# Moving the value-row PSUM copies of the retention mixer from the Vector engine to the Scalar engine, with one weight split reordered

A Trainium2 kernel in raw Bass, reviewed for correctness before it was run.

## The reference

~~~python
import jax, jax.numpy as jnp
from jax import lax
import numpy as np
D_MODEL = 1024
BATCH = 1
SEQ = 256
DEPTH = 2
DEC_BATCH = 8
DEC_SEQ = 1
PAST_LEN = 2048
PAGE_SIZE = 128
POOL_WIDTH = D_MODEL // 2
POOL_WINDOWS = (2, 4, 8, 16)
POOL_GROUPS = len(POOL_WINDOWS)
POOL_GROUP_DIM = POOL_WIDTH // POOL_GROUPS
POOL_BUF = max(POOL_WINDOWS) - 1
RET_HEADS = 8
RET_HEAD_DIM = 64
RET_WIDTH = RET_HEADS * RET_HEAD_DIM
RET_CHUNK = 128
ROPE_THETA = 10000.0
MIX_WIDTH = POOL_WIDTH + RET_WIDTH
IN_WIDTH = POOL_WIDTH + 4 * RET_WIDTH
D_FF = 2816
N_EXPERTS = 8
TOP_K = 2
D_FF_EXPERT = 1408
N_DENSE = (DEPTH + 1) // 2
N_MOE = DEPTH // 2
PLE_DIM = 256
NORM_EPS = 1e-6
kernel_name = "hymba_pool_retention_moe_step"
def rmsnorm(x, g):
    xf = x.astype(jnp.float32)
    y = xf * lax.rsqrt(jnp.mean(xf * xf, axis=-1, keepdims=True) + NORM_EPS)
    return (y * g.astype(jnp.float32)).astype(x.dtype)
def rope(x, pos):
    half = RET_HEAD_DIM // 2
    inv = ROPE_THETA ** (-jnp.arange(half, dtype=jnp.float32) / half)
    ang = pos.astype(jnp.float32)[:, None] * inv[None, :]
    cos = jnp.cos(ang)[None, :, None, :]
    sin = jnp.sin(ang)[None, :, None, :]
    xf = x.astype(jnp.float32)
    x1, x2 = xf[..., :half], xf[..., half:]
    return jnp.concatenate([x1 * cos - x2 * sin, x1 * sin + x2 * cos], axis=-1)
def pool_mixer(u, buf, pos0, w_pool, scale):
    B, L, _ = u.shape
    xp = jnp.concatenate([buf.astype(u.dtype), u], axis=1)
    c = jnp.cumsum(xp.astype(jnp.float32), axis=1)
    c = jnp.pad(c, ((0, 0), (1, 0), (0, 0)))
    end = c[:, POOL_BUF + 1:POOL_BUF + 1 + L]
    pos = pos0 + jnp.arange(L)
    means = []
    for g, w in enumerate(POOL_WINDOWS):
        sl = slice(g * POOL_GROUP_DIM, (g + 1) * POOL_GROUP_DIM)
        s = end[:, :, sl] - c[:, POOL_BUF + 1 - w:POOL_BUF + 1 - w + L, sl]
        cnt = jnp.minimum(pos + 1, w).astype(jnp.float32)[None, :, None]
        means.append(s / cnt)
    mean = jnp.concatenate(means, axis=-1)
    d = (mean - u.astype(jnp.float32)).reshape(B, L, POOL_GROUPS, POOL_GROUP_DIM)
    y = jnp.einsum('blgc,gcd->blgd', d, w_pool.astype(jnp.float32)).reshape(B, L, POOL_WIDTH)
    y = y * scale.astype(jnp.float32)
    return y, xp[:, -POOL_BUF:]
def retention(q, k, v, S0):
    B, L, H, D = q.shape
    C = RET_CHUNK if L % RET_CHUNK == 0 else L
    n = L // C
    log_g = jnp.log1p(-jnp.power(2.0, -5.0 - jnp.arange(H, dtype=jnp.float32)))
    idx = jnp.arange(C, dtype=jnp.float32)
    rel = idx[:, None] - idx[None, :]
    dmask = jnp.where(rel >= 0, jnp.exp(log_g[:, None, None] * jnp.maximum(rel, 0.0)), 0.0)
    xi = jnp.exp(log_g[None, :] * (idx[:, None] + 1.0))
    zeta = jnp.exp(log_g[None, :] * (C - 1.0 - idx)[:, None])
    g_c = jnp.exp(log_g * C)
    def to_chunks(t):
        return t.reshape(B, n, C, H, D).swapaxes(0, 1)
    def step(S, qkv):
        qc, kc, vc = qkv
        sc = jnp.einsum('bnhd,bmhd->bhnm', qc, kc) * dmask[None]
        inner = jnp.einsum('bhnm,bmhe->bnhe', sc, vc)
        cross = jnp.einsum('bnhd,bhde->bnhe', qc, S) * xi[None, :, :, None]
        S = S * g_c[None, :, None, None] + jnp.einsum('bmhd,bmhe->bhde', kc * zeta[None, :, :, None], vc)
        return S, inner + cross
    S, o = lax.scan(step, S0.astype(jnp.float32), (to_chunks(q), to_chunks(k), to_chunks(v)))
    return o.swapaxes(0, 1).reshape(B, L, H, D), S
def mixer(hn, buf, S, pos0, w_in, w_pool, pool_scale, w_o):
    B, L, _ = hn.shape
    z = jnp.einsum('bld,de->ble', hn, w_in)
    u = z[..., :POOL_WIDTH]
    q, k, v, g = jnp.split(z[..., POOL_WIDTH:], 4, axis=-1)
    pos = pos0 + jnp.arange(L)
    q = rope(q.reshape(B, L, RET_HEADS, RET_HEAD_DIM), pos)
    k = rope(k.reshape(B, L, RET_HEADS, RET_HEAD_DIM), pos) * (RET_HEAD_DIM ** -0.5)
    v = v.reshape(B, L, RET_HEADS, RET_HEAD_DIM).astype(jnp.float32)
    o, S_new = retention(q, k, v, S)
    mu = jnp.mean(o, axis=-1, keepdims=True)
    var = jnp.mean(jnp.square(o - mu), axis=-1, keepdims=True)
    o = ((o - mu) * lax.rsqrt(var + NORM_EPS)).reshape(B, L, RET_WIDTH)
    o = o * jax.nn.silu(g.astype(jnp.float32))
    pool_out, buf_new = pool_mixer(u, buf, pos0, w_pool, pool_scale)
    mix = jnp.concatenate([pool_out, o], axis=-1).astype(hn.dtype)
    return jnp.einsum('ble,ed->bld', mix, w_o), buf_new, S_new.astype(S.dtype)
def swiglu(x, wg, wu, wd):
    h = jax.nn.silu(jnp.einsum('bld,df->blf', x, wg)) * jnp.einsum('bld,df->blf', x, wu)
    return jnp.einsum('blf,fd->bld', h, wd)
def moe(x, w_router, wg, wu, wd):
    logits = jnp.einsum('bld,de->ble', x.astype(jnp.float32), w_router.astype(jnp.float32))
    vals, idx = lax.top_k(logits, TOP_K)
    wts = jax.nn.softmax(vals, axis=-1)
    gates = jnp.sum(jax.nn.one_hot(idx, N_EXPERTS, dtype=jnp.float32) * wts[..., None], axis=-2)
    y = jnp.zeros(x.shape, jnp.float32)
    for e in range(N_EXPERTS):
        y = y + gates[..., e:e + 1] * swiglu(x, wg[e], wu[e], wd[e]).astype(jnp.float32)
    return y.astype(x.dtype)
def layer(i, h, p_l, buf, S, pos0, norm1, w_in, w_pool, pool_scale, w_o, norm2,
          ffn_w_gate, ffn_w_up, ffn_w_down, moe_router, moe_w_gate, moe_w_up, moe_w_down,
          w_ple, w_ple_gate):
    mix, buf_new, S_new = mixer(rmsnorm(h, norm1[i]), buf, S, pos0, w_in[i], w_pool[i], pool_scale[i], w_o[i])
    h = h + mix
    hn = rmsnorm(h, norm2[i])
    j = i // 2
    if i % 2 == 0:
        f = swiglu(hn, ffn_w_gate[j], ffn_w_up[j], ffn_w_down[j])
    else:
        f = moe(hn, moe_router[j], moe_w_gate[j], moe_w_up[j], moe_w_down[j])
    h = h + f
    gate = jax.nn.sigmoid(jnp.einsum('bld,de->ble', h, w_ple_gate[i]).astype(jnp.float32))
    e = jnp.einsum('blp,pd->bld', p_l, w_ple[i]).astype(jnp.float32)
    h = h + (gate * e).astype(h.dtype)
    return h, buf_new, S_new
def setup_inputs(seed: int = 0) -> dict:
    key = jax.random.key(seed)
    ks = jax.random.split(key, 24)
    f32 = jnp.float32
    nrm = lambda k, s, sc: jax.random.normal(k, s, f32) * sc
    return {
        "x_prompt": nrm(ks[0], (BATCH, SEQ, D_MODEL), 1.0),
        "x_sample": nrm(ks[1], (DEC_BATCH, DEC_SEQ, D_MODEL), 1.0),
        "state_pool": nrm(ks[2], (DEPTH, DEC_BATCH, POOL_BUF, POOL_WIDTH), 1.0),
        "state_ret": nrm(ks[3], (DEPTH, DEC_BATCH, RET_HEADS, RET_HEAD_DIM, RET_HEAD_DIM), 0.5),
        "p_prompt": nrm(ks[4], (DEPTH, BATCH, SEQ, PLE_DIM), 1.0),
        "p_sample": nrm(ks[5], (DEPTH, DEC_BATCH, DEC_SEQ, PLE_DIM), 1.0),
        "norm1": 1.0 + nrm(ks[6], (DEPTH, D_MODEL), 0.05),
        "w_in": nrm(ks[7], (DEPTH, D_MODEL, IN_WIDTH), D_MODEL ** -0.5),
        "w_pool": nrm(ks[8], (DEPTH, POOL_GROUPS, POOL_GROUP_DIM, POOL_GROUP_DIM), POOL_GROUP_DIM ** -0.5),
        "pool_scale": 1.0 + nrm(ks[9], (DEPTH, POOL_WIDTH), 0.1),
        "w_o": nrm(ks[10], (DEPTH, MIX_WIDTH, D_MODEL), MIX_WIDTH ** -0.5),
        "norm2": 1.0 + nrm(ks[11], (DEPTH, D_MODEL), 0.05),
        "ffn_w_gate": nrm(ks[12], (N_DENSE, D_MODEL, D_FF), D_MODEL ** -0.5),
        "ffn_w_up": nrm(ks[13], (N_DENSE, D_MODEL, D_FF), D_MODEL ** -0.5),
        "ffn_w_down": nrm(ks[14], (N_DENSE, D_FF, D_MODEL), D_FF ** -0.5),
        "moe_router": nrm(ks[15], (N_MOE, D_MODEL, N_EXPERTS), D_MODEL ** -0.5),
        "moe_w_gate": nrm(ks[16], (N_MOE, N_EXPERTS, D_MODEL, D_FF_EXPERT), D_MODEL ** -0.5),
        "moe_w_up": nrm(ks[17], (N_MOE, N_EXPERTS, D_MODEL, D_FF_EXPERT), D_MODEL ** -0.5),
        "moe_w_down": nrm(ks[18], (N_MOE, N_EXPERTS, D_FF_EXPERT, D_MODEL), D_FF_EXPERT ** -0.5),
        "w_ple": nrm(ks[19], (DEPTH, PLE_DIM, D_MODEL), PLE_DIM ** -0.5),
        "w_ple_gate": nrm(ks[20], (DEPTH, D_MODEL, D_MODEL), D_MODEL ** -0.5),
        "final_norm": 1.0 + nrm(ks[21], (D_MODEL,), 0.05),
    }
def reference(x_prompt, x_sample, state_pool, state_ret, p_prompt, p_sample, norm1, w_in, w_pool,
              pool_scale, w_o, norm2, ffn_w_gate, ffn_w_up, ffn_w_down, moe_router, moe_w_gate,
              moe_w_up, moe_w_down, w_ple, w_ple_gate, final_norm):
    hp, hs = x_prompt, x_sample
    Bp = x_prompt.shape[0]
    pool_p, ret_p, pool_s, ret_s = [], [], [], []
    for i in range(DEPTH):
        buf0 = jnp.zeros((Bp, POOL_BUF, POOL_WIDTH), x_prompt.dtype)
        S0 = jnp.zeros((Bp, RET_HEADS, RET_HEAD_DIM, RET_HEAD_DIM), x_prompt.dtype)
        hp, bp, sp = layer(i, hp, p_prompt[i], buf0, S0, 0, norm1, w_in, w_pool, pool_scale, w_o, norm2,
                           ffn_w_gate, ffn_w_up, ffn_w_down, moe_router, moe_w_gate, moe_w_up, moe_w_down,
                           w_ple, w_ple_gate)
        hs, bs, ss = layer(i, hs, p_sample[i], state_pool[i], state_ret[i], PAST_LEN, norm1, w_in, w_pool,
                           pool_scale, w_o, norm2, ffn_w_gate, ffn_w_up, ffn_w_down, moe_router, moe_w_gate,
                           moe_w_up, moe_w_down, w_ple, w_ple_gate)
        pool_p.append(bp); ret_p.append(sp); pool_s.append(bs); ret_s.append(ss)
    y_prompt = rmsnorm(hp, final_norm)
    y_sample = rmsnorm(hs, final_norm)
    return (y_prompt, y_sample, jnp.stack(pool_p), jnp.stack(ret_p), jnp.stack(pool_s), jnp.stack(ret_s))
_drawn_inputs = setup_inputs
def setup_inputs(seed=0):
    import zlib
    import numpy as np
    out = dict(_drawn_inputs(seed))
    spreads = {}
    factors = {}
    for name, (base, spread) in spreads.items():
        noise = np.random.default_rng([zlib.crc32(name.encode()), seed]).standard_normal(out[name].shape)
        drawn = base * np.exp(spread * noise) if base else spread * noise
        out[name] = __import__('jax').numpy.asarray(drawn.astype(out[name].dtype))
    for name, factor in factors.items():
        out[name] = (out[name] * factor).astype(out[name].dtype)
    return out
~~~

## The kernel before

This version passed the check below.

Parts that the change does not touch are left out, as marked.

~~~python
from contextlib import ExitStack
import numpy as np
import concourse.bass as bass
from concourse import mybir
F32 = mybir.dt.float32
F32R = mybir.dt.float32r
I32 = mybir.dt.int32
ALU = mybir.AluOpType
ACT = mybir.ActivationFunctionType
AX_X = mybir.AxisListType.X
P = 128
D = 1024
DC = D // P
NP = 256
NS = 8
T = NP + NS
DEPTH = 2
POOL_W = 512
PC = POOL_W // P
WINDOWS = (2, 4, 8, 16)
BUF = 15
HEADS, HD = 8, 64
RC = 512 // P
FF = 2816
NE = 8
FE = 1408
PLE = 256
EPS = 1e-6
PAST = 2048
CAP = 96
CH = 128
STEPS = ((0, 512), (512, 512), (1024, 384))
PAD = 16
LANE = 32
UNIT = 2048
AHEAD = 2
LOW_COLS, HIGH_COLS = 17408, 7168
LANDINGS = 16
LOOK = 5632
CONST = {}
# ... lines 41 to 47 left out
NCONST = _at
FIRST_CONST = P + 1
# ... lines 50 to 102 left out
Z_ORDER = ((512, "q"), (1024, "k"), (1536, "v"), (0, "u"), (2048, "g"))
W_IN = [("w_in", 0, DC, at + 256 * j, 256) for at, _ in Z_ORDER for j in range(2)]
W_O = [("w_o", 0, DC, 256 * j, 256) for j in range(4)]
PLEU = [("w_ple", 0, 2, 0, D)] + [("w_ple_gate", 0, DC, 256 * j, 256) for j in range(4)]
EC = FE // P
GROUPS = (EC + 1) // 2
# ... lines 109 to 120 left out
PART, PART_CHUNKS, PART_FULL = part_units()
PART_UNITS = len(PART)
STEP_UNITS, STEP_CHUNKS, STEP_FULL = 2 * PART_UNITS, 2 * PART_CHUNKS, 2 * PART_FULL
assert FF == 2 * FE
GU_UNITS = 2 * DC
DOWN = EC
PHASES = [("gu", 0)]
# ... lines 128 to 130 left out
MOE_AT, MOE_COLS = {}, []
# ... lines 132 to 134 left out
FF_UNITS = (STEP_UNITS, len(MOE_COLS))
PLE_FULL = DC - 1 + 4
U_MIX, A_MIX, F_MIX = [0], [0], [0]
U_WO, U_FF, U_PLE, A_WO, A_FF, A_PLE, F_FF = [], [], [], [], [], [], []
# ... lines 139 to 149 left out
N_UNITS = U_MIX[DEPTH]
U_EMB = (U_PLE[0], U_FF[1] - 1)
PART_COLS = [(DC if kind != "down" else EC) * w * P for kind, _, w, _, _ in PART]
COLS, LOADS = [], []
# ... lines 154 to 183 left out
LOW_RING = ring([sum(COLS[u:u + n]) for u, n in LOADS], LOW_COLS)
HIGH_AT, HIGH_LAST = zip(*ring(COLS, HIGH_COLS, U_FF[0] + PART_UNITS + 2 * GROUPS))
LOW_AT, LANDING, LOAD_AFTER = [], [], []
# ... lines 187 to 202 left out
SPLIT_AT = split_table()
# ... lines 204 to 222 left out
CHUNK_FULL = chunk_table()
PARTS_AT = {0: 0, 1: 8, 2: 16, 3: 24, 5: 32}
SQUARES_AT = {1: 0, 3: 8, 4: 16, 6: 24}
GAIN = {0: 0, 1: 2, 3: 1}
NORM_STAGE = {(0, "norm2"): 1, (1, "norm1"): 3, (2, "norm1"): 6}
NORM_ORDER = {(0, "norm1"): 0} | {k: i + 1 for i, k in enumerate(NORM_STAGE)}
AFTER = [["norm1"], [], [], [], [], [],
# ... lines 230 to 234 left out
AMID = {8: 1, 9: 3}
ROPE_AFTER = {4: 0, 5: 1}
LAST = (["norm2"], ["tr0", "tr2", "tr4", "lg", "lt", "tr5", "rt", "pos", "tr1", "tr3", "over"])
TOKEN_ORDER = (0, 2, 4, 5, 1, 3)
LANES = {"o0": 2, "o1": 2, "S": 2, "va": RC}
SIDE, FULL = {}, {}
# ... lines 241 to 252 left out
SIDE_MOE = _at
HID_ORDER = ((0, 1, 2),) + ((2, 0, 1),) * (NE - 1)
PAIRS, STEPS_IN = NE // 2, DC // 2
VALS = NE + 2
BY_DMA = NE - 2
SPARE = T + CAP
GATHER_AFTER = {1: 0, 5: 1, 7: 2, 9: 3}
HID_AFTER = {3: (2, 0), 7: (1,)}
FIRST_GATHER_AFTER = {1: 2, 3: 3}
FIRST_RG_AFTER = 9
RG_AFTER = {1: 6, 3: 4, 5: 4}
FIRST_HID_AFTER = {2: 0, 3: 1, 4: 2}
SUM_AFTER = {11: (0, 1), 12: (2, 3), 13: (4, 5), 14: (6, 7)}
LAST_SCATTER_AFTER = {3: (0, 1), 5: (2, 3), 7: (4, 5), 9: (6, 7)}
# ... lines 267 to 270 left out
OVER_PE, OVER_DVE = 1 + EC + DC, 2 + EC + DC
def program(nc, t):
    with ExitStack() as ctx:
# ... lines 274 to 280 left out
        def sem(name):
            return ctx.enter_context(nc.semaphore(name))
# ... lines 283 to 305 left out
        v = place("v", [P, RC, T], F32, wsum_at)
        sg = place("sg", [P, RC, T])
        upad = place("upad", [P, PC, PAD + T])
        sbd = place("sbd", [P, RC, P])
        o = place("o", [P, RC, T])
        S = place("S", [P, NS, RC, HD])
        kv_at = at[0]
        vb = [place("vb0", [P, NS // 2, RC, HD], F32, ple_at), place("vb1", [P, NS // 2, RC, HD])]
        buf = place("buf", [NS * BUF, POOL_W])
        utail = place("utail", [BUF + NS, POOL_W], F32, at[0] - 4 * POOL_W)
        s2 = place("s2", [P, RC, HD])
        vs2 = place("vs2", [64, RC, HD])
        qm = place("qm", [P, NS, RC, 2])
        vsm, qkp, qkv = (place(n, [P, RC, NS]) for n in ("vsm", "qkp", "qkv"))
        warm = place("warm", [1, 1])
        wpool = place("wpool", [P, PC, P])
        pin = place("pin", [P, 2, T])
        mix_at = at[0]
        mh = place("mh", [P, DC, T], F32R)
        ml = place("ml", [P, DC, T], F32R)
        assert at[0] <= 229344, at[0]
        kz = place("kz", [P, 2, 512], F32, mix_at)
        vrow = place("vrow", [P, 2, RC, 2, HD], F32, mix_at + 4096)
        sc = place("sc", [P, 2, RC, CH], F32, mix_at + 4096 + 4096)
        qxi = place("qxi", [P, RC, CH], F32, mix_at + 4096 + 4096 + 4096)
        oc = place("oc", [P, RC, T], F32, mix_at + 4 * RC * T)
        osq = place("osq", [P, RC, T], F32, mix_at + 12 * RC * T)
        og = place("og", [P, RC, T], F32, arena)
        rvar = place("rvar", [P, T], F32, x_at)
        fh = place("fh", [P, EC, T], F32R, arena)
        fl = place("fl", [P, EC, T], F32R, arena + 4 * EC * T)
# ... lines 337 to 341 left out
        def moe(name, shape, dt=F32):
            x = place(name, shape, dt, cur[0])
            cur[0] += (4 * int(np.prod(shape[1:])) + 31) // 32 * 32
            return x
        xth = moe("xth", [P, 3, D], F32R)
# ... lines 347 to 387 left out
        BLK = ((0, P), (1, P), (2, NS))
        bank = [ctx.enter_context(nc.psum_tensor(f"bank{i}", [P, 512], F32)) for i in range(8)]
# ... lines 390 to 396 left out
        acc_full, acc_free = sem("acc_full"), sem("acc_free")
        side_full, side_free = sem("side_full"), sem("side_free")
        part_hi, part_lo, sq_ready, ss_added = sem("part_hi"), sem("part_lo"), sem("sq_ready"), sem("ss_added")
        std_ready = sem("std_ready")
        zeroed, cosed, roped, silu_g = sem("zeroed"), sem("cosed"), sem("roped"), sem("silu_g")
        s_decayed, s_ready, qm_ready = sem("s_decayed"), sem("s_ready"), sem("qm_ready")
        qkp_ready, vsm_ready = sem("qkp_ready"), sem("vsm_ready")
# ... lines 404 to 409 left out
        dm_ready, sig_ready, routed, rowstd = sem("dm_ready"), sem("sig_ready"), sem("routed"), sem("rowstd")
        xt_hi, y_ready, trow_in = sem("xt_hi"), sem("y_ready"), sem("trow_in")
        pick_ready, rgv_ready, rg_full, rg_ready = sem("pick_ready"), sem("rgv_ready"), sem("rg_full"), sem("rg_ready")
        ga_full, xe_hi, xe_lo = sem("ga_full"), sem("xe_hi"), sem("xe_lo")
        sgate_ready, hid_ready = sem("sgate_ready"), sem("hid_ready")
        tr_full, hh_ready, hl_ready = sem("tr_full"), sem("hh_ready"), sem("hl_ready")
        y_hi, y_lo, pickt_ready, sc_full, h_added = sem("y_hi"), sem("y_lo"), sem("pickt_ready"), sem("sc_full"), sem("h_added")
        over_ready = sem("over_ready")
        o_landed = [sem("o_landed0"), sem("o_landed1")]
        o_mean, o_std, o_norm = sem("o_mean"), sem("o_std"), sem("o_norm")
        o_used, o_silu, o_done, o_scaled = sem("o_used"), sem("o_silu"), sem("o_done"), sem("o_scaled")
        xt_out, xg_in, rows_ready = sem("xt_out"), [sem("xg_in0"), sem("xg_in1")], sem("rows_ready")
        sum_clear, sum_added, sum_in = sem("sum_clear"), sem("sum_added"), sem("sum_in")
        swapped, v_out, vb_in = [sem("swapped0"), sem("swapped1")], sem("v_out"), [sem("vb_in0"), sem("vb_in1")]
        kv_ready, sbd_ready = sem("kv_ready"), sem("sbd_ready")
        o_mh, o_ml = sem("o_mh"), sem("o_ml")
        dve_step, pool_step = sem("dve_step"), sem("pool_step")
        def C(name, rows=P):
            a, n = CONST[name]
            return const[0:rows, a:a + n]
        ident, mean = C("ident"), C("mean")
        decay = C("decay").rearrange("p (a c n) -> p a c n", a=2, c=RC)
        xi = C("xi").rearrange("p (c n) -> p c n", c=RC)
        wsel = C("wsel", NS * BUF).rearrange("p (g b) -> p g b", g=PC)
        def side_bank(l, name):
            if name == "over":
                return 7
            return 4 + (SIDE[l, name] - (SIDE[1, "tr0"] if l == 1 and name in LAST[1] else 0)) % 4
        def chunk_full(eng, n):
            by_unit, count = CHUNK_FULL[n]
            eng.wait_ge(unit_used if by_unit else acc_full, count)
# ... lines 441 to 462 left out
        tokens = nc.dram_tensor("tokens", [T, D], F32, kind="Internal").ap()
        summed = nc.dram_tensor("summed", [SPARE, D], F32, kind="Internal").ap()
        v_rows = nc.dram_tensor("v_rows", [2, NS, RC * HD], F32, kind="Internal").ap()
# ... lines 466 to 477 left out
        def _(sp):
            def load(u, src, n):
                i = LANDING[u]
                assert LOADS[i][0] == u
                if LOAD_AFTER[i]:
                    sp.wait_ge(unit_used, LOAD_AFTER[i])
                sp.dma_start(raw[:, LOW_AT[u]:LOW_AT[u] + n], src).then_inc(raw_landed[i % LANDINGS], 16)
            def load_rows(u, src):
                i = LANDING[u]
                assert LOADS[i][0] == u
# ... lines 488 to 490 left out
                dst = raw[:, LOW_AT[u]:LOW_AT[u] + rows // P * w].rearrange("p (k w) -> p k w", w=w)
                sp.dma_start(dst, src.rearrange("(k p) w -> p k w", p=P)).then_inc(raw_landed[i % LANDINGS], 16)
            def dense(layer, first, specs):
                for j, (name, k0, n, c0, w) in enumerate(specs):
                    load(first + j, t[name][layer][:, n * c0:n * (c0 + w)], n * w)
            def first_rows(half, landed):
# ... lines 497 to 499 left out
                src = t["w_in_rows"][half * n * P:(half + 1) * n * P, 0:w]
                sp.dma_start(dst, src.rearrange("(k p) w -> p k w", p=P)).then_inc(landed, 16)
            def feed_forward():
                for half in range(2):
# ... lines 504 to 538 left out
            with sp.If(sp.value_load(flag[0:1, 0:1], min_val=0, max_val=2 * T) > 0):
                with sp.Fori(0, NE) as e:
                    gate, up, down = (t[name][0][bass.ds(e, 1)].rearrange("a k w -> (a k) w")
                                      for name in ("moe_w_gate", "moe_w_up", "moe_w_down"))
                    for i in range(EC + DC):
                        for a, src in enumerate((gate, up) if i < EC else (down,)):
# ... lines 545 to 547 left out
                            dst = owt[:, a, 0:n * P].rearrange("p (k w) -> p k w", k=n)
                            sp.dma_start(dst, src[:, c * P:(c + 1) * P].rearrange("(k p) w -> p k w", p=P)).then_inc(o_landed[a], 16)
            dense(1, U_PLE[1] + 1 + AHEAD, PLEU[1 + AHEAD:])
            for j in range(4):
# ... lines 552 to 555 left out
        def _(pe):
# ... lines 557 to 563 left out
            def chunk(at, n, u, k, w, m, xhi, xlo, row_ready=None):
# ... lines 565 to 567 left out
                H = unit_hi(u).rearrange("p (k w) -> p k w", k=k)
                L = unit_lo(u).rearrange("p (k w) -> p k w", k=k)
# ... lines 570 to 583 left out
            def first_pair(u):
                H = unit_hi(u).rearrange("p (k w) -> p k w", k=DC)
                L = unit_lo(u).rearrange("p (k w) -> p k w", k=DC)
# ... lines 587 to 599 left out
            def two_chunks(u, n, xhi, xlo, before):
                pe.wait_ge(lo_ready, u + 1)
                H = unit_hi(u).rearrange("p (k w) -> p k w", k=DC)
                L = unit_lo(u).rearrange("p (k w) -> p k w", k=DC)
# ... lines 604 to 611 left out
            def four_chunks(u, n, before, norm, norm_after):
                for first_row, rows in ((0, 6), (6, 2)):
                    for c in range(4):
# ... lines 615 to 617 left out
                        H = unit_hi(u + c // 2).rearrange("p (k w) -> p k w", k=DC)
                        L = unit_lo(u + c // 2).rearrange("p (k w) -> p k w", k=DC)
# ... lines 620 to 666 left out
            def side_step(l, name):
# ... lines 668 to 700 left out
                elif name[:2] == "sc":
# ... lines 702 to 704 left out
                    for c in range(RC):
                        for hp in range(2):
# ... lines 707 to 709 left out
                            if c == RC - 1 and hp == 0:
                                mm.then_inc(side_full, 1)
                elif name == "win":
                    pe.wait_ge(layer_in, 64 * (l + 1))
# ... lines 714 to 716 left out
                elif name == "S":
                    pe.wait_ge(side_free, SIDE[l, "kt1"] + 1)
                    for blk in range(2):
                        for c in range(RC):
                            for a in range(2):
# ... lines 722 to 725 left out
                                if blk and c == RC - 1 and a == 0:
                                    mm.then_inc(side_full, 1)
                elif name in ("o0", "o1"):
                    blk = int(name[1])
                    pe.wait_ge(side_free, max(SIDE[l, f"sc{blk}1"], SIDE[l, f"vt{blk}"]) + 1)
                    if blk:
                        pe.wait_ge(sbd_ready, l + 1)
                        pe.wait_ge(qxi_ready, l + 1)
                    for c in range(RC):
                        for a in range(2):
                            mm = pe.matmul(b[a * HD:(a + 1) * HD, c * CH:(c + 1) * CH], vrow[:, blk, c, a, :], sc[:, a, c, :],
                                           start=True, stop=not blk)
                            if not blk and c == RC - 1 and a == 0:
                                mm.then_inc(side_full, 1)
                        if blk:
                            for a in range(2):
                                own = slice(a * HD, (a + 1) * HD)
                                mm = pe.matmul(b[own, c * CH:(c + 1) * CH], sbd[:, c, own], qxi[:, c, :], start=False, stop=True)
                                if c == RC - 1 and a == 0:
                                    mm.then_inc(side_full, 1)
                elif name[:2] == "qS":
                    mm = state_products(l, int(name[2]), b)
# ... lines 748 to 761 left out
                elif name == "va":
                    pe.wait_ge(osq_ready, RC * (l + 1))
                    for c in range(RC):
                        mm = pe.matmul(b[c * LANE:(c + 1) * LANE, 0:T], C("hvar"), osq[:, c, :], start=True, stop=True)
                        if c < RC - 1:
                            mm.then_inc(side_full, 1)
                elif name[:2] == "rb":
                    pe.wait_ge(side_free, SIDE[l, "va"] + 1)
# ... lines 770 to 796 left out
                elif name == "over":
                    pe.wait_ge(over_ready, 1)
                    mm = pe.matmul(b[0:1, 0:1], over1[:, :], C("valid")[:, 0:1], start=True, stop=True)
                mm.then_inc(side_full, 1)
            def gather(p, i, b):
                for c in range(2):
# ... lines 803 to 856 left out
            def gate_up(e, i):
# ... lines 858 to 865 left out
                H, L = unit_hi(u), unit_lo(u)
                X, Y = xeh[:, k, e % 2, :], xel[:, k, e % 2, :]
# ... lines 868 to 881 left out
            def down(e, i):
                u = U_FF[1] + MOE_AT["d", e] + i
                pe.wait_ge(lo_ready, u + 1)
                H, L = unit_hi(u), unit_lo(u)
# ... lines 886 to 896 left out
                X, Y = hh[:, hid_slot(e, i), :], hl[:, hid_slot(e, i), :]
# ... lines 898 to 985 left out
            for l in range(DEPTH):
# ... lines 987 to 997 left out
                for first_row in (0, PC):
                    for m in range(4):
                        u, n = U_WO[l] + m // 2, A_WO[l] + m
                        H = unit_hi(u).rearrange("p (k w) -> p k w", k=DC)
                        L = unit_lo(u).rearrange("p (k w) -> p k w", k=DC)
# ... lines 1003 to 1049 left out
        def _(act):
            def hi(u):
                i = LANDING[u]
                act.wait_ge(raw_landed[i % LANDINGS], 16 * (i // LANDINGS + 1))
                if HIGH_LAST[u] >= 0:
                    act.wait_ge(unit_used, HIGH_LAST[u] + 1)
                act.activation(unit_hi(u), unit_raw(u), ACT.Copy).then_inc(hi_ready, 1)
            def ahead(u):
                if u + AHEAD < N_UNITS:
                    hi(u + AHEAD)
            def part(stage, m):
                dst = xh if stage in GAIN else mh
                scale = gains[:, GAIN[stage], m:m + 1] if stage in GAIN else 1.0
                act.activation(dst[:, m, :], h[:, m, :], ACT.Copy, scale=scale).then_inc(part_hi, 1)
            def square(stage, m):
                n = SQUARES_AT[stage] + m
# ... lines 1066 to 1080 left out
            def token_hi(i):
                j, half = divmod(i, 2)
                w = BLK[j][1]
                act.wait_ge(side_full, FULL[1, f"tr{i}"])
                if j == 2:
                    act.wait_ge(moe_zeroed, 2)
                act.activation(xth[0:w, j, half * 512:(half + 1) * 512], bank[side_bank(1, f"tr{i}")][0:w, :],
                               ACT.Copy).then_inc(xt_hi, 1)
            def gate(l, m):
                n = A_PLE[l] + 8 + m
                chunk_full(act, n)
                if DC * l + m >= 2:
                    act.wait_ge(ge_ready, DC * l + m - 1)
                act.activation(sgp[:, m % 2, :], bank[n % 4][:, 0:T], ACT.Sigmoid).then_inc(acc_free, 1)
            def emb_out(m):
                chunk_full(act, A_PLE[1] + m)
                act.activation(esb[1][:, m, :], bank[(A_PLE[1] + m) % 4][:, 0:T], ACT.Copy).then_inc(acc_free, 1)
            def norm(l, name):
                act.wait_ge(first_in, 16)
                act.wait_ge(side_full, FULL[l, name])
                i = SIDE[l, name] % 4
                act.activation(rstd[:, :], bank[4 + i][:, 0:T], ACT.Sqrt, bias=C("eps")).then_inc(std_ready, 1)
            def silu_g_part(l, c):
                act.wait_ge(acc_free, A_MIX[l] + 16 + c + 1)
                act.activation(sg[:, c, :], sg[:, c, :], ACT.Silu).then_inc(silu_g, 1)
            def feed_forward():
                for half in range(2):
                    n = Count(half)
                    for i, (kind, c, w, a, _) in enumerate(PART):
                        hi(n.unit + i + AHEAD)
                        if i + half == 0:
                            norm(0, "norm2")
                        for m in range(w):
                            if kind == "gate":
                                act.wait_ge(acc_free, n.chunk + (a + m + 1))
                                act.activation(tg[:, m, :], tg[:, m, :], ACT.Silu).then_inc(silu_f, 1)
                            elif kind == "up":
                                act.wait_ge(acc_free, n.chunk + (a + m + 1))
                                act.activation(fh[:, c + m, :], hv[:, m, :], ACT.Copy).then_inc(f_hi, 1)
            def split_next(u):
                for v in SPLIT_AT.get(u, ()):
                    hi(v)
            def gathered(p, i, b):
                act.wait_ge(ga_full, STEPS_IN * p + i + 1)
                if p == 0:
                    act.activation(xeh[:, 2 * i:2 * i + 2, :, :].rearrange("p c a s -> p (c a s)"), b[:, 0:4 * CAP],
                                   ACT.Copy).then_inc(xe_hi, 1)
                else:
                    act.activation(xeh[:, i % 2 * 4:i % 2 * 4 + 4, i // 2, :],
                                   b[:, 0:4 * CAP].rearrange("p (c s) -> p c s", c=4), ACT.Copy).then_inc(xe_hi, 1)
            def hid_hi(e, s, b):
                n = STEPS[s][1] // P
                at = hid_slot(e, 4 * s)
                act.wait_ge(tr_full, hid_turn(e, s) + 1)
                act.activation(hh[:, at:at + n, :].rearrange("p c s -> p (c s)"), b[:, 0:n * CAP],
                               ACT.Copy).then_inc(hh_ready, 1)
            def silu_gate(e):
                act.wait_ge(rg_ready, e // 2 + 1)
# ... lines 1139 to 1181 left out
            def hi_half(u, half):
                act.wait_ge(raw_landed[LANDING[u]] if u or half else top_in, 16)
                act.activation(unit_half(whi, u, half, HIGH_AT), unit_half(raw, u, half),
                               ACT.Copy).then_inc(hi_ready if half else first_hi, 1)
            act.dma_start(gains[:, :, :], t["gains"]).then_inc(gains_in, 16)
            for i in range(4):
# ... lines 1188 to 1190 left out
            hi_half(0, 0)
            for m in range(DC):
                h_final(act, 0, m)
                part(0, m)
                if m == 1:
                    hi_half(0, 1)
            for half in range(2):
                hi_half(1, half)
            for m in range(5, DC):
                act.activation(first[:, m, :], h[:, m, :], ACT.Square).then_inc(first_sq, 1)
            for l in range(DEPTH):
                for j in range(10):
                    ahead(U_MIX[l] + j)
                    if j == 0:
                        norm(l, "norm1")
                    if j == 7:
                        act.wait_ge(layer_in, 64 * (l + 1))
                        for c in range(RC):
                            act.activation(S[:, :, c, :], S[:, :, c, :], ACT.Copy,
                                           scale=C("gamma")[:, c:c + 1]).then_inc(s_decayed, 1)
                    if j >= 8:
                        half = j - 8
                        act.wait_ge(vb_in[half], 32 * (l + 1))
                        act.wait_ge(roped, 2 * (l + 1))
                        for b in range(NS // 2):
                            for c in range(RC):
                                at = NP + NS // 2 * half + b
                                ins = act.activation(vb[half][:, b, c, :], vb[half][:, b, c, :], ACT.Copy, scale=qk[:, 1, c, at:at + 1])
                        ins.then_inc(kv_ready, 1)
                        silu_g_part(l, 2 * half)
                        silu_g_part(l, 2 * half + 1)
# ... lines 1222 to 1224 left out
                for g in range(PC):
                    act.wait_ge(side_full, FULL[l, f"wp{g}"])
                    act.activation(mh[:, g, :], bank[side_bank(l, f"wp{g}")][:, 0:T], ACT.Copy,
                                   scale=pscale[:, l, g:g + 1]).then_inc(mix_hi, 1)
                act.activation(warm[:, :], C("eps", 1), ACT.Sqrt)
                act.wait_ge(side_full, FULL[l, "va"])
                act.activation(rvar[:, :], bank[side_bank(l, "va")][:, 0:T], ACT.Sqrt, bias=C("eps")).then_inc(stdv_ready, 1)
                for c in range(RC):
                    act.wait_ge(side_free, SIDE[l, f"rb{c}"] + 1)
                    act.activation(mh[:, PC + c, :], og[:, c, :], ACT.Copy).then_inc(mix_hi, 1)
                act.wait_ge(s_ready, 2 * (l + 1))
                act.activation(ph[:, :, :].rearrange("p a n -> p (a n)"), pin[:, :, :].rearrange("p a n -> p (a n)"),
                               ACT.Copy).then_inc(ple_hi, 1)
                for j in range(4):
                    ahead(U_WO[l] + j + (l and j == 3))
                    if l and j == 2:
                        ahead(U_WO[l] + 3)
                    finish_pair(4 if l else 1, 2 * j)
                    if l and j == 2:
                        act.wait_ge(state_out, 128)
                        act.activation(upperr[:, :], C("upper"), ACT.Copy).then_inc(upper_ready, 1)
                        for i in (0, 2, 4):
                            token_hi(i)
                if l == 0:
                    act.wait_ge(state_out, 64)
                if l:
                    for m in range(2):
                        emb_out(m)
                    token_hi(5)
                    act.wait_ge(side_full, FULL[1, "rt"])
                    act.wait_ge(moe_zeroed, 5)
                    b = bank[side_bank(1, "rt")]
# ... lines 1257 to 1266 left out
                    with act.If(act.value_load(flag[0:1, 0:1], min_val=0, max_val=2 * T) > 0):
# ... lines 1268 to 1274 left out
                        for m in range(DC):
                            act.activation(mh[:, m, :], h[:, m, :], ACT.Copy).then_inc(o_mh, 1)
                else:
                    feed_forward()
# ... lines 1279 to 1296 left out
        def _(dve):
# ... lines 1298 to 1303 left out
            def lo(u):
                dve.wait_ge(hi_ready, u + 1)
                dve.tensor_tensor(unit_lo(u), unit_raw(u), unit_hi(u).bitcast(F32), ALU.subtract).then_inc(lo_ready, 1)
            def ahead(u):
                if u + AHEAD < N_UNITS:
                    lo(u + AHEAD)
# ... lines 1310 to 1343 left out
            def side(l, name):
                dve.wait_ge(side_full, FULL[l, name])
                return bank[side_bank(l, name)]
            def side_step(l, name):
                if name in ("norm1", "norm2"):
                    dve.wait_ge(std_ready, NORM_ORDER[l, name] + 1)
                    dve.reciprocal(rstd[:, :], rstd[:, :]).then_inc(side_free, 1)
                    dve.wait_ge(side_free, SIDE[l, name] + 1)
                    return
                b = side(l, name)
                if name[:2] == "kt":
                    last = dve.tensor_tensor(kz[:, int(name[2]), :].rearrange("p (a d) -> p a d", a=HEADS),
                                             b[:, :].rearrange("p (a d) -> p a d", a=HEADS),
                                             C("zeta").unsqueeze(2).to_broadcast([P, HEADS, HD]), ALU.mult)
                elif name[:2] == "vt":
                    last = dve.tensor_copy(vrow[:, int(name[2]), :, :, :].rearrange("p c a e -> p (c a e)"), b[:, :])
                elif name == "vs":
                    dve.wait_ge(zeroed, 4 * (l + 1))
                    src = b[0:NS, :].rearrange("p (c a e) -> p c a e", c=RC, a=2)
                    dve.tensor_copy(vsm[:, :, :], v[:, :, NP:T]).then_inc(vsm_ready, 1)
                    dve.tensor_copy(vs2[0:NS, :, :], src[:, :, 0, :])
                    last = dve.tensor_copy(vs2[32:32 + NS, :, :], src[:, :, 1, :])
                elif name[:2] == "sc":
                    hp = int(name[3])
                    last = dve.tensor_tensor(sc[:, hp, :, :], b[:, :].rearrange("p (c n) -> p c n", c=RC),
                                             decay[:, hp, :, :], ALU.mult)
                elif name == "win":
                    dve.wait_ge(acc_free, A_MIX[l] + 16)
                    last = dve.tensor_tensor(wsum[:, :, PAD + NP:], b[:, 0:PC * NS].rearrange("p (g s) -> p g s", g=PC),
                                             upad[:, :, PAD + NP:], ALU.add)
                elif name == "S":
                    dve.wait_ge(zeroed, 4 * (l + 1))
                    half = RC * HD
                    first_half = b[:, 0:half].rearrange("p (c e) -> p c e", c=RC)
                    for hp in range(2):
                        rows = slice(hp * HD, (hp + 1) * HD)
                        last = dve.tensor_copy(sbd[rows, :, rows], first_half[rows, :, :])
                    last.then_inc(sbd_ready, 1)
                    step(dve.tensor_tensor(s2[:, :, :], first_half, C("gchunk").unsqueeze(2).to_broadcast([P, RC, HD]), ALU.mult))
                    last = dve.tensor_tensor(s2[:, :, :], s2[:, :, :], b[:, half:2 * half].rearrange("p (c e) -> p c e", c=RC),
                                             ALU.add)
                elif name in ("o0", "o1"):
                    a = int(name[1]) * CH
                    last = dve.tensor_copy(o[:, :, a:a + CH], b[:, :].rearrange("p (c n) -> p c n", c=RC))
                elif name[:2] == "qS":
                    src = b[0:HD, 0:NS * RC].rearrange("p (s c a) -> p a c s", s=NS // 2, c=RC)
                    own = slice(NP + int(name[2]) * (NS // 2), NP + (int(name[2]) + 1) * (NS // 2))
                    dve.tensor_copy(o[0:HD, :, own], src[:, 0, :, :])
                    last = dve.tensor_copy(o[HD:P, :, own], src[:, 1, :, :])
                elif name == "qk":
                    dve.wait_ge(vsm_ready, l + 1)
# ... lines 1395 to 1413 left out
                elif name[:2] == "rb":
# ... lines 1415 to 1419 left out
                    return
                last.then_inc(side_free, 1)
            def rope(l, a):
                qs = (sg, o)[a]
# ... lines 1424 to 1467 left out
            def bc(x):
                return x[:, :].unsqueeze(2).to_broadcast([P, 3, NE])
            def best(src, top, out):
                tie = C("tie").unsqueeze(1).to_broadcast([P, 3, NE])
                step(dve.tensor_reduce(top[:, :], src[:, :, :], AX_X, ALU.max))
# ... lines 1473 to 1476 left out
            def route():
# ... lines 1478 to 1480 left out
                for j, w in BLK:
                    last = dve.tensor_copy(r["lg"][0:w, j, :], b[0:w, j * NE:(j + 1) * NE])
                last.then_inc(side_free, 1)
                dve.wait_ge(side_free, SIDE[1, "lt"] + 1)
                best(r["lg"], m1, r["one"])
# ... lines 1486 to 1641 left out
                    dve.wait_ge(o_scaled, e * DC + (m + 1))
                    dve.tensor_tensor(h[:, m, :], h[:, m, :], osg[:, :], ALU.add).then_inc(o_done, 1)
            def lo_half(u, half):
                dve.wait_ge(hi_ready if half else first_hi, u + 1)
                dve.tensor_tensor(unit_half(wlo, u, half), unit_half(raw, u, half), unit_half(whi, u, half, HIGH_AT).bitcast(F32),
                                  ALU.subtract).then_inc(lo_ready if half else first_lo, 1)
            lo_half(0, 0)
            for m in range(DC):
                finish(0, m)
                if m == 1:
                    lo_half(0, 1)
            for half in range(2):
                lo_half(1, half)
            for l in range(DEPTH):
                for j in range(10):
                    ahead(U_MIX[l] + j)
                    if j == 0:
                        side_step(l, "norm1")
                    z_chunk(l, 2 * j)
                    for name in AFTER[j][:AMID.get(j, 0)]:
                        side_step(l, name)
                    z_chunk(l, 2 * j + 1)
                    for name in AFTER[j][AMID.get(j, 0):]:
                        if name == "norm1":
                            continue
                        side_step(l, name)
                        if name == "tail":
                            for g in range(PC):
                                pool_diff(l, g)
                    if j in ROPE_AFTER:
                        dve.wait_ge(const_in, 64)
                        rope(l, ROPE_AFTER[j])
                    if j == 6:
                        dve.tensor_tensor(qxi[:, :, :], qk[:, 0, :, CH:2 * CH], xi, ALU.mult).then_inc(qxi_ready, 1)
                for name in AFTER[10]:
                    side_step(l, name)
                mix_part(l, RC - 1)
                dve.wait_ge(ple_hi, l + 1)
                dve.tensor_tensor(pl[:, :, :], pin[:, :, :], ph[:, :, :].bitcast(F32), ALU.subtract).then_inc(ple_lo, 1)
                for j in range(4):
                    if l and j == 0:
                        ahead(U_WO[l] + j)
                    for m in (2 * j, 2 * j + 1):
                        if l == 0 and m == DC - 1:
                            ahead(U_WO[l] + j)
                        add_h(A_WO[l] + m, m)
                        if l:
                            dve.wait_ge(acc_free, A_WO[1] + m + 1)
                            dve.tensor_scalar(hg[:, m, :], h[:, m, :], gains[:, 3, m:m + 1], None, ALU.mult).then_inc(hg_ready, 1)
                    if l == 0 and j < 3 or l and j:
                        ahead(U_WO[l] + j + (l and j == 3))
                    if l and j == 2:
                        ahead(U_WO[l] + 3)
                        dve.wait_ge(state_out, 128)
                        for i in (0, 2, 4):
# ... lines 1697 to 1737 left out
        def _(pool):
# ... lines 1739 to 1802 left out
            for l in range(DEPTH):
                if l:
                    pool.wait_ge(gated, DC)
                    pool.wait_ge(state_out, 64)
                pool.memset(upad[:, :, 0:PAD], 0.0).then_inc(zeroed, 1)
                pool.memset(sbd[:, :, :], 0.0).then_inc(zeroed, 1)
                pool.memset(vs2[:, :, :], 0.0).then_inc(zeroed, 1)
                pool.memset(qm[:, :, :, :], 0.0).then_inc(zeroed, 1)
                pool.wait_ge(const_in, 64)
                for a in range(2):
# ... lines 1813 to 1828 left out
                pool.wait_ge(roped, 2 * l + 1)
                pool.wait_ge(zeroed, 4 * (l + 1))
                pool.wait_ge(cosed, 2 * (l + 1))
                for a in range(2):
# ... lines 1833 to 1836 left out
                pool.tensor_tensor(qkp[:, :, :], qk[:, 0, :, NP:T], qk[:, 1, :, NP:T], ALU.mult).then_inc(qkp_ready, 1)
                pool.wait_ge(side_free, SIDE[l, "vs"] + 1)
                for a in range(2):
                    pool.dma_start(v_rows[a], vs2[32 * a:32 * a + NS, :, :].rearrange("p c e -> p (c e)")).then_inc(v_out, 16)
                pool.wait_ge(v_out, 32 * (l + 1))
                for half in range(2):
                    for a in range(2):
                        pool.dma_start(vb[half][a * HD:(a + 1) * HD, :, :, :].rearrange("p s c e -> p (s c e)"),
                                       v_rows[a, 4 * half:4 * half + 4].rearrange("s x -> (s x)").partition_broadcast(HD)
                                       ).then_inc(vb_in[half], 16)
                pool.wait_ge(side_full, FULL[l, "vt1"])
                wtmp = sq[:, :, :].rearrange("p a n -> p (a n)")
                pool.wait_ge(acc_free, A_MIX[l] + 16)
# ... lines 1850 to 1864 left out
                for half in range(2):
                    own = slice(4 * half, 4 * half + 4)
                    pool.wait_ge(side_full, FULL[l, f"qS{half}"])
                    pool.wait_ge(kv_ready, 2 * l + half + 1)
                    pool.tensor_tensor(S[:, own, :, :], S[:, own, :, :], vb[half][:, :, :, :], ALU.add).then_inc(s_ready, 1)
# ... lines 1870 to 1900 left out
_OUTS = {"y": [P, DC, T], "new_pool_prompt": [DEPTH, 1, BUF, POOL_W],
         "new_ret_prompt": [DEPTH, 1, HEADS, HD, HD], "new_pool_sample": [DEPTH, NS, BUF, POOL_W],
         "new_ret_sample": [DEPTH, P, NS, RC, HD]}
def kernel(**inputs):
# ... lines 1905 to 1943 left out
    t = {k: nc.dram_tensor(f"in_{k}", list(x.shape), F32, kind="ExternalInput").ap() for k, x in arrays.items()}
    t |= {k: nc.dram_tensor(f"out_{k}", s, F32, kind="ExternalOutput").ap() for k, s in _OUTS.items()}
# ... lines 1946 to 1953 left out
~~~

## The change

In each layer's mixer the Vector engine is loaded with rotary work and weight splits while the transposed value rows wait in PSUM. The change lets the Scalar engine copy them into `vs2` and `vrow` in a new `value_rows(l)` step at unit 6. The Vector engine keeps ownership of `side_free`: it waits on the new semaphore `rows_copied`, does a one-element copy into `given`, and releases the bank. The low-part split of mixer unit 9 is pulled forward to just before the unit 6 side steps.

~~~diff
--- before.py
+++ after.py
@@ -317,8 +317,9 @@
         vs2 = place("vs2", [64, RC, HD])
         qm = place("qm", [P, NS, RC, 2])
         vsm, qkp, qkv = (place(n, [P, RC, NS]) for n in ("vsm", "qkp", "qkv"))
         warm = place("warm", [1, 1])
+        given = place("given", [1, 1])
         wpool = place("wpool", [P, PC, P])
         pin = place("pin", [P, 2, T])
         mix_at = at[0]
         mh = place("mh", [P, DC, T], F32R)
@@ -421,8 +422,9 @@
         xt_out, xg_in, rows_ready = sem("xt_out"), [sem("xg_in0"), sem("xg_in1")], sem("rows_ready")
         sum_clear, sum_added, sum_in = sem("sum_clear"), sem("sum_added"), sem("sum_in")
         swapped, v_out, vb_in = [sem("swapped0"), sem("swapped1")], sem("v_out"), [sem("vb_in0"), sem("vb_in1")]
         kv_ready, sbd_ready = sem("kv_ready"), sem("sbd_ready")
+        rows_copied = sem("rows_copied")
         o_mh, o_ml = sem("o_mh"), sem("o_ml")
         dve_step, pool_step = sem("dve_step"), sem("pool_step")
         def C(name, rows=P):
             a, n = CONST[name]
@@ -1099,8 +1101,18 @@
                 act.wait_ge(first_in, 16)
                 act.wait_ge(side_full, FULL[l, name])
                 i = SIDE[l, name] % 4
                 act.activation(rstd[:, :], bank[4 + i][:, 0:T], ACT.Sqrt, bias=C("eps")).then_inc(std_ready, 1)
+            def value_rows(l):
+                act.wait_ge(zeroed, 4 * (l + 1))
+                act.wait_ge(side_full, FULL[l, "vs"])
+                src = bank[side_bank(l, "vs")][0:NS, :].rearrange("p (c a e) -> p c a e", c=RC, a=2)
+                act.activation(vs2[0:NS, :, :], src[:, :, 0, :], ACT.Copy)
+                act.activation(vs2[32:32 + NS, :, :], src[:, :, 1, :], ACT.Copy).then_inc(rows_copied, 1)
+                for blk in range(2):
+                    act.wait_ge(side_full, FULL[l, f"vt{blk}"])
+                    act.activation(vrow[:, blk, :, :, :].rearrange("p c a e -> p (c a e)"), bank[side_bank(l, f"vt{blk}")][:, :],
+                                   ACT.Copy).then_inc(rows_copied, 1)
             def silu_g_part(l, c):
                 act.wait_ge(acc_free, A_MIX[l] + 16 + c + 1)
                 act.activation(sg[:, c, :], sg[:, c, :], ACT.Silu).then_inc(silu_g, 1)
             def feed_forward():
@@ -1202,8 +1214,10 @@
                 for j in range(10):
                     ahead(U_MIX[l] + j)
                     if j == 0:
                         norm(l, "norm1")
+                    if j == 6:
+                        value_rows(l)
                     if j == 7:
                         act.wait_ge(layer_in, 64 * (l + 1))
                         for c in range(RC):
                             act.activation(S[:, :, c, :], S[:, :, c, :], ACT.Copy,
@@ -1355,15 +1369,15 @@
                     last = dve.tensor_tensor(kz[:, int(name[2]), :].rearrange("p (a d) -> p a d", a=HEADS),
                                              b[:, :].rearrange("p (a d) -> p a d", a=HEADS),
                                              C("zeta").unsqueeze(2).to_broadcast([P, HEADS, HD]), ALU.mult)
                 elif name[:2] == "vt":
-                    last = dve.tensor_copy(vrow[:, int(name[2]), :, :, :].rearrange("p c a e -> p (c a e)"), b[:, :])
+                    dve.wait_ge(rows_copied, 3 * l + 2 + int(name[2]))
+                    last = dve.tensor_copy(given[:, :], b[0:1, 0:1])
                 elif name == "vs":
                     dve.wait_ge(zeroed, 4 * (l + 1))
-                    src = b[0:NS, :].rearrange("p (c a e) -> p c a e", c=RC, a=2)
                     dve.tensor_copy(vsm[:, :, :], v[:, :, NP:T]).then_inc(vsm_ready, 1)
-                    dve.tensor_copy(vs2[0:NS, :, :], src[:, :, 0, :])
-                    last = dve.tensor_copy(vs2[32:32 + NS, :, :], src[:, :, 1, :])
+                    dve.wait_ge(rows_copied, 3 * l + 1)
+                    last = dve.tensor_copy(given[:, :], b[0:1, 0:1])
                 elif name[:2] == "sc":
                     hp = int(name[3])
                     last = dve.tensor_tensor(sc[:, hp, :, :], b[:, :].rearrange("p (c n) -> p c n", c=RC),
                                              decay[:, hp, :, :], ALU.mult)
@@ -1653,15 +1667,18 @@
             for half in range(2):
                 lo_half(1, half)
             for l in range(DEPTH):
                 for j in range(10):
-                    ahead(U_MIX[l] + j)
+                    if j != 7:
+                        ahead(U_MIX[l] + j)
                     if j == 0:
                         side_step(l, "norm1")
                     z_chunk(l, 2 * j)
                     for name in AFTER[j][:AMID.get(j, 0)]:
                         side_step(l, name)
                     z_chunk(l, 2 * j + 1)
+                    if j == 6:
+                        ahead(U_MIX[l] + 7)
                     for name in AFTER[j][AMID.get(j, 0):]:
                         if name == "norm1":
                             continue
                         side_step(l, name)
~~~

## The check

The check is the build for the chip, then a run in the instruction-level simulator with its race detector on. The run must end, and the outputs must be finite and agree with the reference within bounds. The ways it can end:

A. it passes
B. a data race: two accesses to the same memory (SBUF, PSUM or DRAM) that nothing orders, a PSUM bank conflict among them
C. a semaphore race: a wait that different increments can meet, or an increment or clear that is not ordered with a wait and can change what the wait sees
D. deadlock or hang: instructions wait on each other for ever, whether the build finds the cycle, the simulator stops, or the run times out
E. NaN or inf turns up in an output or on the way
F. wrong values: finite, but they differ from the reference by more than the check allows
G. a read of memory that was never written or still holds another tile's data, or an access out of bounds
H. the build refuses the kernel: no space, an operand or instruction that the hardware rules do not allow, or a check of the builder such as low-precision accumulation
I. the chip stops the program with an error

## The review, before the run

**Deadlock, the largest structural risk.** On the Scalar engine, `value_rows(l)` sits after hi(8) and before hi(9), counting units from `U_MIX[l]`. It waits for `side_full` of vs, vt0 and vt1. On the Vector engine, lo(9) now comes after `z_chunk` 13 and before the `AFTER[6]` side steps, and it needs hi(9). So PE must reach vt1 without any `side_free` from those steps.

There are four side banks, and norm1's bank is already free. The cycle closes only if vt1 is the fifth or later side step after norm1. The lists are hidden, but there are clues:
- S reads `vrow` and waits only for kt1, which suggests vt0 and vt1 come before kt1.
- The vector-side rope of k runs after unit 5. The value transposes do not need it, so they naturally come first.
- Pool frees `v` (aliased at `wsum_at`) after `FULL[l, "vt1"]`, so vt1 looks like the last transpose of `v`.

With vs, vt0, vt1 leading, they are steps 1 to 3 after norm1 and need no release.

PE's other needs are met. lo(7) and lo(8) precede the blocked point. Chunks 14 and 15 reuse accumulators freed by chunks 10 and 11. hi(9) in a 7168-column ring of 2048-column units reuses unit 6's space, not unit 7's.

**`rows_copied` counts.** Scalar increments are one for vs, one for vt0 and one for vt1, so three per layer. The waits are `3 * l + 1` and `3 * l + 2 + int(name[2])`: 1, 2, 3 and then 4, 5, 6. One engine makes all increments, in order.

**`vs2`.** Pool's memset comes first, through `act.wait_ge(zeroed, 4 * (l + 1))`. The first copy carries no increment, but the later copy on the same in-order engine does; the old code relied on the same pattern. Pool's DMA waits for `side_free` of vs, which the Vector engine raises only after `rows_copied`.

**`vrow`.** Readers S, o0 and o1 still wait on `side_free`, which now implies the Scalar write. The tile lies over `mh` and `oc`. In layer 1 the Scalar engine writes it after layer 1's `side_full`, which follows all of PE's layer 0 reads. PE had itself waited for the low parts, so the vector reads of `mh` are covered too.

**PSUM banks.** The Vector engine reads `b[0:1, 0:1]` only after the Scalar read of that bank is counted. PE reuses the bank only after `side_free`. Element (0,0) is written by each transpose.

**`given`, the place of least trust in what is visible.** The Vector engine writes the same element for vs, vt0 and vt1, and no semaphore orders one write after the previous. Nothing reads the tile, and all writers are one strict-FIFO engine, so only a detector strict about same-engine write-after-write would object. The kernel's explicit `step(...)` visibly guards a same-engine read after write, which this is not.

**Split order.** lo(8), lo(9), lo(10) keep their sequence because j = 7 skips its `ahead`. `lo_ready` therefore still counts units correctly, and lo(9) is issued once per layer.

**Later Scalar waits.** At j = 8 `vb_in` needs Pool's DMA, which needs the vector vs step, which needs hi(9). hi(9) is issued at j = 7, so there is no cycle.

**Operands and numerics.** `ACT.Copy` of fp32 keeps the values. Source partitions 0–7 going to 32–39 start on quadrant boundaries, as before. Shapes are [8, 4, 64] and [128, 512] on both sides.

**Space.** `given` adds one small slot below `assert at[0] <= 229344`. The remaining slack is not visible, but ring sizes in steps of 1024 columns make an exact fill unlikely.

Chances: A 66%, B 14%, C 2%, D 11%, E 1%, F 1%, G 1%, H 4%, I 0%.

Forecast: A.

## The result

The version failed with a data race.

~~~text
RaceCondition: Single-core race (core 0)
WRITE(given_85) without proper synchronization with prior op WRITE(given_85) which is DVE instruction #41, but this WRITE is only synchronized with DVE instructions through #34.
Prior Instruction I-9132 : DVE TensorCopy wait:S[rows_copied]>=1 out=[dt.float32@given_85_set:[[1, 1], [1, 1]]] in=[dt.float32@bank5_set:[[512, 1], [1, 1]]]  update:S[side_free]++1
Current Instruction I-9135 : DVE TensorCopy wait:S[rows_copied]>=2 out=[dt.float32@given_85_set:[[1, 1], [1, 1]]] in=[dt.float32@bank6_set:[[512, 1], [1, 1]]]  update:S[side_free]++1
~~~

## The repair

A later version passed the same check. Against the failing version:

~~~diff
--- before.py
+++ after.py
@@ -312,19 +312,19 @@
         kv_at = at[0]
         vb = [place("vb0", [P, NS // 2, RC, HD], F32, ple_at), place("vb1", [P, NS // 2, RC, HD])]
         buf = place("buf", [NS * BUF, POOL_W])
         utail = place("utail", [BUF + NS, POOL_W], F32, at[0] - 4 * POOL_W)
         s2 = place("s2", [P, RC, HD])
         vs2 = place("vs2", [64, RC, HD])
         qm = place("qm", [P, NS, RC, 2])
         vsm, qkp, qkv = (place(n, [P, RC, NS]) for n in ("vsm", "qkp", "qkv"))
         warm = place("warm", [1, 1])
-        given = place("given", [1, 1])
+        given = place("given", [1, 3 * DEPTH])
         wpool = place("wpool", [P, PC, P])
         pin = place("pin", [P, 2, T])
         mix_at = at[0]
         mh = place("mh", [P, DC, T], F32R)
         ml = place("ml", [P, DC, T], F32R)
         assert at[0] <= 229344, at[0]
         kz = place("kz", [P, 2, 512], F32, mix_at)
         vrow = place("vrow", [P, 2, RC, 2, HD], F32, mix_at + 4096)
         sc = place("sc", [P, 2, RC, CH], F32, mix_at + 4096 + 4096)
@@ -1365,24 +1365,24 @@
                     dve.wait_ge(side_free, SIDE[l, name] + 1)
                     return
                 b = side(l, name)
                 if name[:2] == "kt":
                     last = dve.tensor_tensor(kz[:, int(name[2]), :].rearrange("p (a d) -> p a d", a=HEADS),
                                              b[:, :].rearrange("p (a d) -> p a d", a=HEADS),
                                              C("zeta").unsqueeze(2).to_broadcast([P, HEADS, HD]), ALU.mult)
                 elif name[:2] == "vt":
                     dve.wait_ge(rows_copied, 3 * l + 2 + int(name[2]))
-                    last = dve.tensor_copy(given[:, :], b[0:1, 0:1])
+                    last = dve.tensor_copy(given[:, 3 * l + 1 + int(name[2]):3 * l + 2 + int(name[2])], b[0:1, 0:1])
                 elif name == "vs":
                     dve.wait_ge(zeroed, 4 * (l + 1))
                     dve.tensor_copy(vsm[:, :, :], v[:, :, NP:T]).then_inc(vsm_ready, 1)
                     dve.wait_ge(rows_copied, 3 * l + 1)
-                    last = dve.tensor_copy(given[:, :], b[0:1, 0:1])
+                    last = dve.tensor_copy(given[:, 3 * l:3 * l + 1], b[0:1, 0:1])
                 elif name[:2] == "sc":
                     hp = int(name[3])
                     last = dve.tensor_tensor(sc[:, hp, :, :], b[:, :].rearrange("p (c n) -> p c n", c=RC),
                                              decay[:, hp, :, :], ALU.mult)
                 elif name == "win":
                     dve.wait_ge(acc_free, A_MIX[l] + 16)
                     last = dve.tensor_tensor(wsum[:, :, PAD + NP:], b[:, 0:PC * NS].rearrange("p (g s) -> p g s", g=PC),
                                              upad[:, :, PAD + NP:], ALU.add)
                 elif name == "S":
~~~

## Which parts matter

Each of these was run through the same check:

- only the part of the repair at lines 321 to 321 (from `given = place("given", [1, 1])`) of the failing version: was refused by the build ("AssertionError: tensor_copy free size mismatch: AP[0] has 6 elements per partition, AP[1] has 1 elements per partition /   line 1963, in kernel: program(nc, t) /   line 1310, in program: @block.vector")
- only the part of the repair at lines 1374 to 1374 (from `last = dve.tensor_copy(given[:, :], b[0:1, 0:1])`) of the failing version: was refused by the build ("IndexError: slice (Some(1), Some(2), None) for dimension 1 is out of range [0, 1] for [1, 1] /   line 1963, in kernel: program(nc, t) /   line 1310, in program: @block.vector")
- only the part of the repair at lines 1379 to 1379 (from `last = dve.tensor_copy(given[:, :], b[0:1, 0:1])`) of the failing version: was refused by the build ("IndexError: slice (Some(3), Some(4), None) for dimension 1 is out of range [0, 1] for [1, 1] /   line 1963, in kernel: program(nc, t) /   line 1310, in program: @block.vector")
- the repair without its part at lines 321 to 321 (from `given = place("given", [1, 1])`) of the failing version: was refused by the build ("IndexError: slice (Some(1), Some(2), None) for dimension 1 is out of range [0, 1] for [1, 1] /   line 1963, in kernel: program(nc, t) /   line 1310, in program: @block.vector")
- the repair without its part at lines 1374 to 1374 (from `last = dve.tensor_copy(given[:, :], b[0:1, 0:1])`) of the failing version: was refused by the build ("AssertionError: tensor_copy free size mismatch: AP[0] has 6 elements per partition, AP[1] has 1 elements per partition /   line 1963, in kernel: program(nc, t) /   line 1310, in program: @block.vector")
- the repair without its part at lines 1379 to 1379 (from `last = dve.tensor_copy(given[:, :], b[0:1, 0:1])`) of the failing version: was refused by the build ("AssertionError: tensor_copy free size mismatch: AP[0] has 6 elements per partition, AP[1] has 1 elements per partition /   line 1963, in kernel: program(nc, t) /   line 1310, in program: @block.vector")

## Why

The fault is one scratch element used as the target of several Vector copies. The change adds `given = place("given", [1, 1])`. Both the `vs` branch and the `vt` branch then end in `last = dve.tensor_copy(given[:, :], b[0:1, 0:1])`. The copy exists to carry `last.then_inc(side_free, 1)`; its value is used nowhere.

The two instructions in the message can be counted out. The `vs` branch waits for `3 * l + 1`, which is 1 in layer 0, and that is I-9132 with `S[rows_copied]>=1`. The `vt` branch waits for `3 * l + 2 + int(name[2])`, which is 2 for `vt0` in layer 0, and that is I-9135 with `S[rows_copied]>=2`. They read bank5 and bank6, so only the destination clashes.

Nothing orders the second write after the first has completed.
- Before the second copy the Vector engine waits on `side_full` (in `side(l, name)`) and on `rows_copied`.
- `rows_copied` is raised only by Scalar copies in `value_rows(l)`. The increment for `vt0` follows a wait on `side_full` there, not on anything the first dummy copy raises.
- The first dummy copy raises `side_free`. The second does not wait for that count, directly or through another engine.

So when the second write is issued, the latest Vector instruction known to be complete is #34, while the earlier write is #41. Program order between two copies on the Vector engine does not count for this detector as completion.

The version before did not have this conflict. Its copies out of PSUM in these branches went to `vs2[0:NS]`, `vs2[32:32 + NS]`, `vrow[:, 0]` and `vrow[:, 1]`, which do not overlap. Moving the real copies to the Scalar engine put all the dummy ones on one element.

The repair gives each copy its own column. `given` becomes `[1, 3 * DEPTH]`, six columns with `DEPTH = 2`. `vs` writes column `3 * l` (0 and 3), and `vt` writes column `3 * l + 1 + int(name[2])` (1, 2 and 4, 5). Every element is written once, so no pair is left to order. This removes the conflict rather than hiding it, though the value itself never mattered.

All three edits are needed together. Every run of one part alone, and every run with one part left out, was refused by the build, either for a slice out of range or for a free size mismatch of 6 elements against 1. Those refusals show that shape and indices depend on each other. None reached the simulator, so they do not say which pairs of writes would still race.

The repair leaves the counts of `rows_copied`, the Scalar copies into `vs2` and `vrow`, and the early `ahead(U_MIX[l] + 7)` as they were, and the repaired version passes with them. Removing the fault needed no change to them.

Not settled:
- The message names only the `vs` to `vt0` pair. In the code shown, nothing orders the `vt1` write after the `vt0` write either, but some lines are hidden and no message shows it.
- It is not shown whether three columns reused by both layers would pass (not run).
- Keeping one element and waiting before each later copy for the `side_free` count of the previous one should also order the writes (not run). It would hold the Vector engine at each such step.

## On a chip

No harm to an output is to be expected on a chip: the change adds `given` and only writes it, so whichever write lands last is never seen. This rests on the code. The Trainium skill, "VectorE: DVE Perf Modes", reports stale same-engine reads after a write when no semaphore stands between, but nothing shown measures two unordered writes.

## The review in hindsight

The review found the place and described the fault, then chose another letter. It named `given` as least trusted, noted that "no semaphore orders one write after the previous", and gave B 14%. It then set the matter aside: "Nothing reads the tile, and all writers are one strict-FIFO engine, so only a detector strict about same-engine write-after-write would object." A race detector was part of the check, and its strictness was the open question. The answer was assumed to be lenient.

Code already printed hinted the other way, though neither place is a pure write after write. In `side_step`, `dve.reciprocal(rstd[:, :], rstd[:, :]).then_inc(side_free, 1)` is followed at once by a Vector wait on its own `side_free`. The `step(...)` around the first `s2` operation guards a second operation that also overwrites `s2`. The review rightly called that a guard on a read after a write; the second operation is a write after a write as well.

Comparing destinations would also have shown that the hazard was new: the replaced copies wrote separate regions, the new ones a single element.

The remaining findings, on counts, `vs2`, `vrow`, banks and split order, agree with the repaired version passing with those lines unchanged.

## What to carry to other kernels

When a real copy is replaced by a dummy that only carries a semaphore increment, check the dummy's destination like any other buffer. Two writes to the same element from the Vector engine need a wait that covers the first one's completion, or an explicit drain between them, even if nothing reads the value: this detector did not accept program order. Giving each dummy write its own element removes the conflict between those writes without adding a wait. Once an access is found to be unordered, "nobody reads it" bears on harm on a chip, but does not settle whether a race check passes.
